# A change to a kernel

A Trainium2 kernel in Tile for eight cores. Each change is traced through the code before it is run; then its result is given, and at the end why.

## The inputs

From the reference program:

~~~python
D_MODEL = 1024
BATCH = 1
SEQ = 512
DEPTH = 2
N_EVEN = (DEPTH + 1) // 2
N_ODD = DEPTH // 2
NORM_EPS = 1e-6
D_FF = 4 * D_MODEL
LRU_WIDTH = D_MODEL // 2
LRU_BLOCKS = 8
LRU_BLOCK = LRU_WIDTH // LRU_BLOCKS
CONV_WIDTH = 4
LRU_C = 8.0
RWKV_WIDTH = D_MODEL // 2
RWKV_HEAD = 64
RWKV_HEADS = RWKV_WIDTH // RWKV_HEAD
DECAY_LORA = 64
AAA_LORA = 64
GATE_LORA = 128
RWKV_LN_EPS = 64e-5
RWKV_COLS = 3 * RWKV_WIDTH + DECAY_LORA + AAA_LORA + GATE_LORA
AB_IN = 2 * LRU_WIDTH + RWKV_COLS
RET_HEADS = 4
RET_QK = D_MODEL
RET_V = 2 * D_MODEL
RET_DK = RET_QK // RET_HEADS
RET_DV = RET_V // RET_HEADS
RET_CHUNK = 128
RET_EPS = 1e-6
ROPE_BASE = 10000.0
RET_IN = 2 * RET_QK + 2 * RET_V
kernel_name = "hybrid_rglru_rwkv7_retention_trunk"
~~~

The reference program's inputs, by name, type and shape, before any split over the cores:

~~~text
x: bfloat16 [1, 512, 1024]
norm_mix_pre: bfloat16 [2, 1024]
norm_mix_post: bfloat16 [2, 1024]
norm_ffn_pre: bfloat16 [2, 1024]
norm_ffn_post: bfloat16 [2, 1024]
ffn_w_in: bfloat16 [2, 1024, 4096]
ffn_w_out: bfloat16 [2, 4096, 1024]
ab_w_in: bfloat16 [1, 1024, 2816]
ab_w_out: bfloat16 [1, 1024, 1024]
lru_conv_w: bfloat16 [1, 4, 512]
lru_conv_b: bfloat16 [1, 512]
lru_wa: bfloat16 [1, 8, 64, 64]
lru_ba: bfloat16 [1, 512]
lru_wx: bfloat16 [1, 8, 64, 64]
lru_bx: bfloat16 [1, 512]
lru_lambda: bfloat16 [1, 512]
rwkv_mu: bfloat16 [1, 1792]
rwkv_w0: bfloat16 [1, 512]
rwkv_w2: bfloat16 [1, 64, 512]
rwkv_a0: bfloat16 [1, 512]
rwkv_a2: bfloat16 [1, 64, 512]
rwkv_g2: bfloat16 [1, 128, 512]
rwkv_k_k: bfloat16 [1, 512]
rwkv_k_a: bfloat16 [1, 512]
rwkv_r_k: bfloat16 [1, 512]
rwkv_ln_w: bfloat16 [1, 512]
rwkv_ln_b: bfloat16 [1, 512]
ret_w_in: bfloat16 [1, 1024, 6144]
ret_w_out: bfloat16 [1, 2048, 1024]
~~~

## The kernel

This version passes the check below. Parts that the changes do not touch are left out, as marked.

~~~python
import numpy as np
import concourse.bass as bass
from concourse import mybir
AF = mybir.ActivationFunctionType
OP = mybir.AluOpType
BF = mybir.dt.bfloat16
F32 = mybir.dt.float32
AX = mybir.AxisListType
RG = [list(range(8))]
ALL = ("core_a", "core_b", "hbm")
try:
    import ml_dtypes
    NPBF = ml_dtypes.bfloat16
except ImportError:
    import jax.numpy as _jnp
    NPBF = _jnp.bfloat16
def input_shard_spec():
    v = (None, ALL)
    return {
        "ffn_w_in": (None, None, ALL),
        "ffn_w_out": (None, ALL, None),
        "lru_conv_w": (None, None, ALL),
# ... lines 23 to 46 left out
    same = (s // 64) == (t // 64)
# ... lines 48 to 57 left out
    cst = np.concatenate([mu_strict, mu_incl, ml_strict, eye, -eye, blk, shup, shdn, cen], axis=1)
    rot = np.concatenate([cos, sin], axis=1)
    return cst.astype(NPBF), rot.astype(NPBF), dm.astype(NPBF)
def kernel(tc, ins, outs):
    nc = tc.nc
    out = outs[0]
    V, S, G, PE = nc.vector, nc.scalar, nc.gpsimd, nc.tensor
# ... lines 65 to 69 left out
    with tc.sbuf_pool(name="sb", bufs=1) as pool, tc.psum_pool(name="ps", bufs=8) as pp:
# ... lines 71 to 73 left out
        def T(shape, dt=F32, tag=None, bufs=1, main=False):
            cnt[0] += 1
            n = tag or ("t%d" % cnt[0])
            return (pool if main else cur[0]).tile(list(shape), dt, name="%s_%d" % (n, cnt[0]), tag=n, bufs=bufs)
        def P(shape=(128, 512), dt=F32):
            cnt[0] += 1
            return pp.tile(list(shape), dt, name="p%d" % cnt[0], tag="ps")
        pid = nc.sync.partition_id()
        pid_a = nc.scalar.partition_id()
        def table(name):
            tc.keep_in_program_order(nc.scalar.preload_act_table_set(name))
        LNEXP, TANH = "natural_log_exp_and_others", "exp_and_others"
# ... lines 86 to 89 left out
        cst = T([128, 1152], BF, main=True)
        MUS, MUI, MLS = cst[:, 0:128], cst[:, 128:256], cst[:, 256:384]
        EYE, NEYE, BLK = cst[:, 384:512], cst[:, 512:640], cst[:, 640:768]
        SHUP, SHDN = cst[:, 768:896], cst[:, 896:1024]
        CEN = cst[:, 1024:1152]
# ... lines 95 to 105 left out
        MR, MK, MV, MDW, MDA, MDG = 13, 14, 15, 16, 17, 18
# ... lines 107 to 117 left out
        def load_w(o, base):
            nc.sync.dma_start(out=abw[:, :, o:o + 64], in_=wsrc[:, :, bass.ds(pid * 64 + base, 64)])
# ... lines 120 to 137 left out
        xo = T([64, 1024], BF)
        nc.sync.dma_start(out=xo[:], in_=ins["x"][0, bass.ds(pid * 64, 64), :])
        abo = T([128, 8, 1024], BF, main=True)
        for hh in range(2):
# ... lines 142 to 149 left out
        def load_ffn(l):
            nc.sync.dma_start(out=fi[l][:], in_=ins["ffn_w_in"][l, :, :].rearrange("(k p) c -> p k c", p=128))
            nc.sync.dma_start(out=fo[l][:], in_=ins["ffn_w_out"][l, :, :].rearrange("(k p) c -> p k c", p=128))
# ... lines 153 to 172 left out
        order.__enter__()
        def warm(n, w=512):
            pw_ = P()
            for i in range(n):
                PE.matmul(pw_[:, 0:w], ones[:], wones[:, 0:w], start=True, stop=True)
# ... lines 178 to 183 left out
        EPS, LNEPS, C15, LQ, LH, TINY = [kc[:, j:j + 1] for j in range(6)]
# ... lines 185 to 196 left out
        junk2 = T([128, 1024], BF)
# ... lines 198 to 223 left out
        for hh in range(2):
# ... lines 225 to 228 left out
        def vc(i):
            return vec[:, i:i + 1]
# ... lines 231 to 246 left out
        def group(col):
            ps = P()
            for kt in range(8):
                for hh in range(2):
                    PE.matmul(ps[hh * 64:hh * 64 + 64, 0:259], abw[:, kt, col:col + 64],
                              xT[:, kt, hh * 256:hh * 256 + 259], start=(kt == 0), stop=(kt == 7))
            return ps
        def mix(ps, mi, dt=F32):
            t1 = T([128, 256], tag="mixt", bufs=3)
            act(t1[:], ps[:, 3:259], AF.Copy, scale=om[:, mi - MR:mi - MR + 1])
            o = T([128, 256], dt)
            V.scalar_tensor_tensor(o[:], ps[:, 2:258], vc(mi), t1[:], OP.mult, OP.add)
            return o
        def half_mm(wi, rhs):
            ps = P()
            for hh in range(2):
                hs = slice(hh * 64, hh * 64 + 64)
                PE.matmul(ps[hs, 0:256], w2[hs, wi, :], rhs[hs, :], start=True, stop=True)
            return ps
        def t2(ap):
            return ap.rearrange("p (j t) -> p j t", j=2)
# ... lines 268 to 270 left out
        for hh in range(2):
# ... lines 272 to 284 left out
        L = T([128, 256])
# ... lines 286 to 313 left out
        for hh in range(2):
# ... lines 315 to 317 left out
            t1 = T([128, 256], tag="mixt", bufs=3)
            act(t1[:], psd[:, 1:257], AF.Copy, scale=om[:, 5:6])
            dg = T([128, 256])
            V.scalar_tensor_tensor(dg[:], psd[:, 0:256], vc(MDG), t1[:], OP.mult, OP.add)
            dgs.append(dg)
            if hh == 0:
                act(eN[:], Lr[:], AF.Exp, scale=-1.0)
                pr = half_mm(2, cvb)
                pi = half_mm(3, cvb)
                Tr = T([128, 256])
                act(Tr[:], pr[:, 0:256], AF.Tanh, scale=0.5, bias=hv[:, BA:BA + 1])
                Ti = T([128, 256])
                act(Ti[:], pi[:, 0:256], AF.Tanh, scale=0.5, bias=hv[:, BX:BX + 1])
                act(dg[:], dg[:], AF.Tanh, scale=0.5)
        act(eX[:], Lx[:], AF.Exp)
        kx = mix(group(64), MK)
        act(eP[:], Lr[:], AF.Exp)
        kk2 = T([128, 256], BF)
        T2 = T([128, 256])
        agt = T([128, 256])
        act(dgs[1][:], dgs[1][:], AF.Tanh, scale=0.5)
        act(kk2[:], kx[:], AF.Square, scale=vc(KK))
        rx = mix(group(0), MR)
        act(T2[:], Tr[:], AF.Tanh, scale=cc[:, 0:1], bias=cc[:, 0:1])
        act(agt[:], ag2[:], AF.Tanh, scale=0.7978845608028654)
        pk = P()
# ... lines 344 to 346 left out
        for hh in range(2):
            G.tensor_scalar(sdg[:, hh * 256:(hh + 1) * 256], dgs[hh][:], 0.5, 0.5, OP.mult, OP.add)
        kkr = T([128, 256])
        V.tensor_scalar(kkr[:], kx[:], vc(KK), None, OP.mult)
# ... lines 351 to 356 left out
        kp = T([128, 256])
        V.tensor_scalar(kp[:], aa[:], vc(KA), oka[:], OP.mult, OP.add)
        V.tensor_tensor(kp[:], kp[:], kx[:], OP.mult)
        gel = T([128, 256])
        V.scalar_tensor_tensor(gel[:], agt[:], 1.0, agx[:], OP.add, OP.mult)
        iu = T([128, 256])
        V.scalar_tensor_tensor(iu[:], Ti[:], 1.0, cva[:], OP.add, OP.mult)
        act(kn[:], kn[:], AF.Ln, scale=float(2.0 ** 30))
        act(kn[:], kn[:], AF.Exp, scale=-0.5, bias=C15)
        kt_ = T([128, 256], BF)
        V.tensor_tensor(kt_[:], kp[:], eN[:], OP.mult)
        ZR = T([128, 2, 2, 128], BF)
        V.tensor_tensor(ZR[:, :, 1, :], t2(rx[:]), t2(eP[:]), OP.mult)
        bt = T([128, 256], BF)
        V.tensor_tensor(bt[:], bf_[:], kn[:], OP.mult)
        V.tensor_tensor(ZR[:, :, 0, :], t2(zf[:]), t2(kn[:]), OP.mult)
        rkb = T([128, 256], BF)
        V.scalar_tensor_tensor(rkb[:], rx[:], vc(RK), kp[:], OP.mult, OP.mult)
        la, lb = T([128, 256]), T([128, 256])
        act(la[:], T2[:], AF.Ln, scale=2.0, bias=TINY)
        act(lb[:], T2[:], AF.Ln, bias=1.0)
        G.tensor_tensor(la[:], la[:], lb[:], OP.subtract)
        aL = T([128, 256])
        act(aL[:], Tr[:], AF.Exp, scale=cc[:, 1:2], bias=cc[:, 1:2])
        psg = P((128, 2, 2, 64))
        for hh in range(2):
            for j in range(2):
                PE.matmul(psg[:, hh, j, :], sdg[:, hh * 256 + j * 128:hh * 256 + (j + 1) * 128], g2[:], start=True, stop=True)
        pt = P((128, 3, 2, 128), BF)
        psv = P((128, 2, 128))
        for j in range(2):
            PE.matmul(psv[:, j, :], vx[:, j * 128:(j + 1) * 128], CEN, start=True, stop=True)
        def tok_t(n, src):
            for j in range(2):
                PE.transpose(pt[:, n, j, :], src[:, j * 128:(j + 1) * 128], EYE)
        tok_t(0, vx)
        warm(12, 128)
        tok_t(2, kt_)
        warm(12, 128)
        tok = T([128, 4, 2, 2, 64], BF)
        act(tok[:, 3].rearrange("p b c d -> p b (c d)"), psv[:], AF.Copy)
        MZR = cst[:, 0:256].rearrange("p (a t) -> p a t", a=2).unsqueeze(1).to_broadcast([128, 2, 2, 128])
        MLB = MLS.unsqueeze(1).to_broadcast([128, 2, 128])
        BT = T([128, 2, 2, 2, 128], BF)
        KT = T([128, 2, 2, 2, 128], BF)
        A0_ = T([128, 2, 2, 128], BF)
        psB, psK, psA = [P((128, 2, 2, 128)) for _ in range(2)], [P((128, 2, 2, 128)) for _ in range(2)], [P((128, 2, 128)) for _ in range(2)]
        def pair_mm(dst, lhs, rhs):
            for j in range(2):
                for hh in range(2):
                    hs = slice(hh * 64, hh * 64 + 64)
                    js = slice(j * 128, j * 128 + 128)
                    PE.matmul(dst[hh][:, j], lhs(hs, js, j), rhs(hs, js, j), start=True, stop=True)
        pair_mm(psB, lambda hs, js, j: bt[hs, js], lambda hs, js, j: ZR[hs, j, :, :])
        pair_mm(psA, lambda hs, js, j: ZR[hs, j, 0, :], lambda hs, js, j: bt[hs, js])
        pair_mm(psK, lambda hs, js, j: kt_[hs, js], lambda hs, js, j: ZR[hs, j, :, :])
        tok_t(1, bt)
        act(tok[:, 0:3].rearrange("p a b c d -> p (a b c d)"), pt[:].rearrange("p a b c -> p (a b c)"), AF.Copy)
        MUB = MUS.unsqueeze(1).to_broadcast([128, 2, 128])
        MIB = MUI.unsqueeze(1).to_broadcast([128, 2, 128])
        for hh in range(2):
            V.tensor_tensor(BT[:, hh, :, 0, :], psB[hh][:, :, 0, :], MUB, OP.mult)
            V.tensor_tensor(A0_[:, hh], psA[hh][:], MLB, OP.mult)
        for hh in range(2):
            V.tensor_tensor(KT[:, hh], psK[hh][:], MZR, OP.mult)
        for hh in range(2):
            V.tensor_tensor(BT[:, hh, :, 1, :], psB[hh][:, :, 1, :], MIB, OP.mult)
        D = T([128, 4])
        dd = T([128, 4])
        V.tensor_tensor(dd[:, 1:4], Lm[:, 1:4], Lm[:, 0:3], OP.subtract)
        le = T([128, 2], F32)
        V.tensor_tensor(le[:, 0:1], L[:, 255:256], Lm[:, 3:4], OP.subtract)
        leh = T([128, 2], BF)
        V.tensor_copy(leh[:, 0:1], le[:, 0:1])
        V.tensor_tensor(le[:, 1:2], le[:, 0:1], leh[:, 0:1], OP.subtract)
        V.tensor_copy(leh[:, 1:2], le[:, 1:2])
        psX = [P((128, 2, 128)) for _ in range(2)]
        X = [T([128, 2, 128], BF, tag="X%d" % hh, bufs=2) for hh in range(2)]
        def evac_x(hh, dst):
            act(dst, psX[hh][:], AF.Copy)
        AT = [BT[:, hh, :, 0, :] for hh in range(2)]
        AN = [A0_[:, hh] for hh in range(2)]
        for p in range(6):
            nAT, nAN = [], []
            if p < 5:
                for hh in range(2):
                    pn = P((128, 2, 2, 128))
                    for j in range(2):
                        PE.matmul(pn[:, 0, j, :], AN[hh][:, j], AT[hh][:, j], start=True, stop=True)
                        PE.matmul(pn[:, 1, j, :], AT[hh][:, j], AN[hh][:, j], start=True, stop=True)
                    ap_ = T([128, 2, 2, 128], BF, tag="pow%d" % hh, bufs=2)
                    if hh == 0:
                        V.tensor_copy(ap_[:], pn[:])
                    else:
                        act(ap_[:], pn[:], AF.Copy)
                    nAT.append(ap_[:, 0])
                    nAN.append(ap_[:, 1])
            if p == 0:
                for hh in range(2):
                    hs = slice(hh * 64, hh * 64 + 64)
                    for j in range(2):
                        PE.matmul(psX[hh][:, j, 0:64], ZR[hs, j, 0, :], NEYE[hs, hh * 64:hh * 64 + 64], start=(j == 0), stop=True, skip_group_check=True)
                        PE.matmul(psX[hh][:, j, 64:128], KT[:, hh, j, 0, :], tok[:, 3, j, hh, :], start=False, stop=True, skip_group_check=True)
            for hh in range(2):
                evac_x(hh, X[hh][:])
            for hh in range(2):
                for j in range(2):
                    PE.matmul(psX[hh][:, j, :], AT[hh][:, j], X[hh][:, j], start=False, stop=True, skip_group_check=True)
            warm(2, 128)
            X = [T([128, 2, 128], BF, tag="X%d" % hh, bufs=2) for hh in range(2)]
            AT, AN = nAT, nAN
            if p == 0:
                psb = P((128, 2, 2))
                for j in range(2):
                    PE.matmul(psb[:, j, :], rkb[:, j * 128:(j + 1) * 128], BLK[:, 0:128:64], start=True, stop=True)
                pl = P()
                PE.matmul(pl[:, 0:1], SHUP, leh[:, 0:1], start=True, stop=False)
                PE.matmul(pl[:, 0:1], SHUP, leh[:, 1:2], start=False, stop=True)
                V.tensor_tensor(dd[:, 0:1], pl[:, 0:1], Lm[:, 0:1], OP.add)
                bon = T([128, 2, 2])
                V.tensor_copy(bon[:], psb[:])
                bv = T([128, 2, 2, 64])
                G.tensor_tensor(bv[:], tok[:, 0].rearrange("p j h c -> p h j c"),
                                bon[:].rearrange("p j h -> p h j").unsqueeze(3).to_broadcast([128, 2, 2, 64]), OP.mult)
                G.tensor_tensor(bv[:].rearrange("p h j c -> p (h j) c"), bv[:].rearrange("p h j c -> p (h j) c"),
                                lnwb[:, 1, :].unsqueeze(1).to_broadcast([128, 4, 64]), OP.add)
                gw = T([128, 2, 2, 64])
                V.tensor_tensor(gw[:].rearrange("p h j c -> p (h j) c"), psg[:].rearrange("p h j c -> p (h j) c"),
                                lnwb[:, 0, :].unsqueeze(1).to_broadcast([128, 4, 64]), OP.mult)
                act(la[:], la[:], AF.Exp, scale=0.5, bias=LQ)
                dr = T([128, 256])
                G.tensor_tensor(dr[:], la[:], iu[:], OP.mult)
            if p == 1:
                act(D[:], dd[:], AF.Exp)
                hl = T([128, 256])
                V.tensor_tensor_scan(hl[0:64, :], aL[0:64, :], dr[0:64, :], 0.0, OP.mult, OP.add)
                hb_ = T([128, 2], BF)
                hb32 = T([128, 1])
                V.memset(hb_[64:128, :], 0.0)
                V.tensor_copy(hb_[0:64, 0:1], hl[0:64, 255:256])
                V.tensor_tensor(hb32[0:64, :], hl[0:64, 255:256], hb_[0:64, 0:1], OP.subtract)
                V.tensor_copy(hb_[0:64, 1:2], hb32[0:64, :])
            if p == 2:
                gb = T([128, 2, 2, 64], BF)
                V.tensor_tensor(gb[:], psg[:], bv[:], OP.mult)
            if p == 3:
                pse = P()
                PE.matmul(pse[:, 0:1], SHUP, hb_[:, 0:1], start=True, stop=False)
                PE.matmul(pse[:, 0:1], SHUP, hb_[:, 1:2], start=False, stop=True)
                hi = T([128, 1])
                V.tensor_copy(hi[64:128, :], pse[64:128, 0:1])
                V.tensor_tensor_scan(hl[64:128, :], aL[64:128, :], dr[64:128, :], hi[64:128, 0:1], OP.mult, OP.add)
                yab = T([128, 256], BF)
                G.tensor_tensor(yab[:], hl[:], gel[:], OP.mult)
                p0f = pay0[:].rearrange("p s t -> p (s t)")
                G.tensor_copy(p0f[0:64, 0:256], yab[0:64, :])
        for hh in range(2):
            evac_x(hh, X[hh][:])
        pxo = P((128, 8, 64), BF)
        for kt in range(8):
            PE.transpose(pxo[:, kt, :], xo[:, kt * 128:(kt + 1) * 128], EYE[0:64, 0:64])
        V.tensor_copy(h[:], pxo[:])
        psh = P()
        PE.matmul(psh[:, 0:256], SHDN, yab[:], start=True, stop=True)
        V.tensor_copy(p0f[0:64, 256:512], psh[0:64, 0:256])
        psM = [P((128, 4, 64)) for _ in range(2)]
        psN = [P((128, 4, 64)) for _ in range(2)]
        fresh = set()
        for c in range(7):
            hh, j, ch = c // 4, (c // 2) % 2, c % 2
            ts_ = slice(ch * 64, ch * 64 + 64)
            d = c + 1
            dh = slice((d // 4) * 64, (d // 4) * 64 + 64)
            new = (ch, d // 4) not in fresh
            fresh.add((ch, d // 4))
            PE.matmul(psN[ch][dh, d % 4, :], tok[ts_, 1, j, hh, :], X[hh][ts_, j, 64:128], start=new, stop=False, skip_group_check=True)
            PE.matmul(psN[ch][dh, d % 4, :], tok[ts_, 2, j, hh, :], tok[ts_, 3, j, hh, :], start=False, stop=(c == 0), skip_group_check=True)
        for c in range(1, 7):
            hh, j, ch = c // 4, (c // 2) % 2, c % 2
            ts_ = slice(ch * 64, ch * 64 + 64)
            sh = slice(hh * 64, hh * 64 + 64)
            PE.matmul(psM[ch][sh, c % 4, :], X[hh][ts_, j, 0:64], tok[ts_, 1, j, hh, :], start=(c in (1, 2, 4, 5)), stop=False, skip_group_check=True)
            PE.matmul(psM[ch][sh, c % 4, :], EYE[ts_, ts_], EYE[ts_, ts_], start=False, stop=True, skip_group_check=True)
        MT = T([128, 4, 64], BF)
        act(MT[0:64, 1:4:2, :], psM[1][0:64, 1:4:2, :], AF.Copy)
        act(MT[0:64, 2, :], psM[0][0:64, 2, :], AF.Copy)
        act(MT[64:128, 0:3:2, :], psM[0][64:128, 0:3:2, :], AF.Copy)
        act(MT[64:128, 1, :], psM[1][64:128, 1, :], AF.Copy)
        St = T([128, 4, 64], BF)
        V.tensor_scalar(St[0:64, 1, :], psN[0][0:64, 1, :], D[0:64, 1:2], None, OP.mult)
        psE = P((128, 2, 128))
        for j in range(2):
            for hh in range(2):
                hs = slice(hh * 64, hh * 64 + 64)
                PE.matmul(psE[hs, j, :], X[hh][:, j, 0:64], BT[:, hh, j, 1, :], start=True, stop=True)
        ET = T([128, 2, 128], BF)
        V.tensor_tensor(ET[:], psE[:], ZR[:, :, 1, :], OP.add)
        psY = [P((128, 2, 64)) for _ in range(2)]
        for hh in range(2):
            for j in range(2):
                PE.matmul(psY[hh][:, j, :], BT[:, hh, j, 1, :], X[hh][:, j, 64:128], start=(j == 0), stop=False, skip_group_check=True)
                PE.matmul(psY[hh][:, j, :], KT[:, hh, j, 1, :], tok[:, 3, j, hh, :], start=False, stop=True, skip_group_check=True)
        def state_y(c):
            hh, j, ch = c // 4, (c // 2) % 2, c % 2
            hs = slice(hh * 64, hh * 64 + 64)
            PE.matmul(psY[hh][ch * 64:ch * 64 + 64, j, :], ET[hs, j, ch * 64:ch * 64 + 64], St[hs, c % 4, :], start=False, stop=True, skip_group_check=True)
        yv = T([128, 2, 2])
        ysq = T([128, 2, 2, 64])
        yt = T([128, 2, 2, 64], BF)
        pyt = [P((128, 256)) for _ in range(2)]
        def finish_a(hh):
            act(ysq[:, hh, 0, :], psY[hh][:, 0, :], AF.Square, accum_out=yv[:, hh, 0:1])
            act(ysq[:, hh, 1, :], psY[hh][:, 1, :], AF.Square, accum_out=yv[:, hh, 1:2])
            act(yv[:, hh, :], yv[:, hh, :], AF.Ln, scale=1.0 / 64, bias=LNEPS)
            act(yv[:, hh, :], yv[:, hh, :], AF.Exp, scale=-0.5)
            for j in range(2):
                V.scalar_tensor_tensor(yt[:, hh, j, :], psY[hh][:, j, :], yv[:, hh, j:j + 1], gw[:, hh, j, :], OP.mult, OP.mult)
        def finish_gb(hh):
            for j in range(2):
                PE.matmul(pyt[hh][64:128, j * 128:(j + 1) * 128], gb[:, hh, j, :], EYE, start=(j == 0), stop=False, skip_group_check=True)
        def finish_b(hh):
            for j in range(2):
                PE.matmul(pyt[hh][64:128, j * 128:(j + 1) * 128], yt[:, hh, j, :], EYE, start=False, stop=True, skip_group_check=True)
            V.tensor_copy(p0f[64:128, hh * 256:hh * 256 + 256], pyt[hh][64:128, :])
        finish_gb(0)
        finish_gb(1)
        for c in range(0, 7):
            d = c + 1
            ch = c % 2
            sh = slice((c // 4) * 64, (c // 4) * 64 + 64)
            dh = slice((d // 4) * 64, (d // 4) * 64 + 64)
            if c > 0:
                PE.matmul(psN[ch][dh, d % 4, :], MT[sh, c % 4, :], St[sh, c % 4, :], start=False, stop=True, skip_group_check=True)
                state_y(c)
                warm(3, 128)
                V.tensor_scalar(St[dh, d % 4, :], psN[ch][dh, d % 4, :], D[dh, d % 4:d % 4 + 1], None, OP.mult)
            if c == 3:
                finish_a(0)
        state_y(7)
        finish_a(1)
        finish_b(0)
        finish_b(1)
        order.__exit__(None, None, None)
        order = tc.manual_schedule(engines={mybir.EngineType.Activation, mybir.EngineType.PE, mybir.EngineType.DVE})
        order.__enter__()
        def a2a(dst, src):
            with tc.collective(replica_groups=RG, shared_outs=[dst], sems=1) as co:
                (recv,) = co.sems
                inc = co.remote_dma_broadcast_einops(dst, src, remote_sem=recv, rearrange="R P S F -> S P R F")
                co.wait_inc(recv, inc, acquire=[dst])
        def allgather(*pairs):
            dsts = [d for d, _ in pairs]
            with tc.collective(replica_groups=RG, shared_outs=dsts, sems=len(pairs)) as co:
                incs = [co.remote_dma_broadcast_einops(d, s, remote_sem=sem, repeat="R P F -> S P R F")
                        for (d, s), sem in zip(pairs, co.sems)]
                for d, sem, inc in zip(dsts, co.sems, incs):
                    co.wait_inc(sem, inc, acquire=[d])
        class Exchange:
            def __init__(self, dsts):
                self.dsts = dsts
                self.cm = tc.collective(replica_groups=RG, shared_outs=dsts, sems=len(dsts))
                self.co = self.cm.__enter__()
                self.sems = list(self.co.sems)
                self.inc = {}
            def a2a(self, i, src):
                self.inc[i] = self.co.remote_dma_broadcast_einops(self.dsts[i], src, remote_sem=self.sems[i], rearrange="R P S F -> S P R F")
            def ag(self, i, src):
                self.inc[i] = self.co.remote_dma_broadcast_einops(self.dsts[i], src, remote_sem=self.sems[i], repeat="R P F -> S P R F")
            def wait(self):
                for i, inc in self.inc.items():
                    self.co.wait_inc(self.sems[i], inc, acquire=[self.dsts[i]])
                self.cm.__exit__(None, None, None)
        def flat(ap):
            return ap.rearrange("p k t -> p (k t)")
        def bc(g, n):
            return g.unsqueeze(2).to_broadcast([128, g.shape[1], n])
        def rowb(r, k):
            return r.unsqueeze(1).to_broadcast([128, k, r.shape[1]])
        HV = [slice(0, 4), slice(4, 8)]
        HT = [slice(0, 32), slice(32, 64)]
        def hg_old(g):
            o = T([128, 8, 64], F32, tag="hgo", bufs=1)
            G.tensor_tensor(o[:], h[:], bc(g, 64), OP.mult)
            return o
        def rstd(ps, w, sl=None):
            r = T([128, w], F32, tag="r%d" % w, bufs=2)
            act(r[:], ps, AF.Ln, scale=1.0 / 1024, bias=EPS)
            act(r[:], r[:], AF.Exp, scale=-0.5)
            return r
        def post_send(pm, gpost, l, hgo):
            gg = T([128, 8], F32, tag="gg", bufs=2)
# ... lines 648 to 650 left out
            for q in range(2):
                sq = T([128, 4, 64], BF, tag="sq%d" % q, bufs=2)
                act(sq[:], pm[q][:], AF.Square)
                V.tensor_tensor(tg[:, HV[q], :], pm[q][:], bc(gg[:, HV[q]], 64), OP.mult)
                for k in range(4):
# ... lines 656 to 658 left out
            for q in range(2):
                V.tensor_tensor(tg[:, :, HT[q]], tg[:, :, HT[q]], rowb(r[:, HT[q]], 8), OP.mult)
                hg = T([128, 8, 32], BF, tag="hg%d" % q, bufs=2)
                V.tensor_tensor(hg[:], tg[:, :, HT[q]], hgo[:, :, HT[q]], OP.add)
                d = T([128, 8, 8, 32], BF, tag="hT%d" % q, bufs=2)
                hT.append(d)
                pairs.append((d[:].rearrange("p r k t -> p r (k t)"), flat(hg[:])))
            allgather(*pairs)
            for q in range(2):
# ... lines 668 to 672 left out
        class FFN:
            def __init__(self, l, hT):
                self.l, self.hT = l, hT
                self.hid = [T([128, 4, 256], BF, tag="hid%d" % q) for q in range(2)]
                self.pm = [None, None]
                self.rc = [[], []]
            def inp(self, q, mts):
                for mt in mts:
                    pb = P((128, 256))
                    for kt in range(8):
                        PE.matmul(pb[:].rearrange("p (r t) -> p r t", r=8), fi[self.l][:, kt, mt * 128:(mt + 1) * 128], self.hT[q][:, :, kt, :],
                                  start=(kt == 0), stop=(kt == 7))
                    rl = T([128, 256], BF, tag="rl", bufs=2)
                    act(rl[:], pb[:], AF.Relu)
                    V.tensor_tensor(self.hid[q][:, mt, :], rl[:], rl[:], OP.mult)
# ... lines 688 to 700 left out
            def out(self, q, pairs, sends=None):
                l, hid = self.l, self.hid[q]
                for pr_ in pairs:
                    if pr_ % 2 == 0:
                        self.pay = T([128, 8, 4, 32], BF, tag="pay%d%d" % (q, pr_ // 2))
                    po = P((128, 2, 256))
                    for kt in range(4):
                        for c in range(2):
                            ct = pr_ * 2 + c
                            PE.matmul(po[:, c, :], fo[l][:, kt, ct * 128:(ct + 1) * 128], hid[:, kt, :],
                                      start=(kt == 0 and c == 0), stop=(kt == 3), skip_group_check=True)
                    src = po[:].rearrange("p c (s t) -> p c s t", s=8)
                    dst = self.pay[:, :, (pr_ % 2) * 2:(pr_ % 2) * 2 + 2, :].rearrange("p s c t -> p c s t")
                    if pr_ % 2 == 0:
                        act(dst, src, AF.Copy)
                    else:
                        V.tensor_copy(dst, src)
                        src = self.pay[:].rearrange("p s c t -> p s (c t)")
                        if sends is None:
                            rc = T([128, 8, 4, 32], BF, tag="rcv%d%d" % (q, pr_ // 2))
                            a2a(rc[:].rearrange("p r c t -> p r (c t)"), src)
                            self.rc[q].append(rc)
                        else:
                            sends(pr_ // 2, src)
            def exchange(self, extra):
                self.rc[1] = [T([128, 8, 4, 32], BF, tag="rcv1%d" % i) for i in range(2)]
                return Exchange([rc[:].rearrange("p r c t -> p r (c t)") for rc in self.rc[1]] + [extra])
            def sum(self, q):
                pm = P((128, 8, 32))
                for i, rc in enumerate(self.rc[q]):
                    for rr in range(8):
                        PE.matmul(pm[:, HV[i], :], EYE, rc[:, rr, :, :], start=(i == 0 and rr == 0), stop=(rr == 7), skip_group_check=True)
                self.pm[q] = pm
            def sq1(self, q, gpost):
                self.s1 = T([128, 8, 32], BF, tag="s1", bufs=2)
                act(self.s1[:], self.pm[q][:], AF.Square)
                self.t = T([128, 8, 32], F32, tag="pt", bufs=2)
                V.tensor_tensor(self.t[:], self.pm[q][:], bc(gpost, 32), OP.mult)
            def mm1(self, q):
                ps = P((128, 32))
                for i in range(2):
                    PE.matmul(ps[:], ones[0:1, :], self.ex[:, i, HT[q]], start=(i == 0), stop=False)
                for k in range(8):
                    PE.matmul(ps[:], ones[:], self.s1[:, k, :], start=False, stop=(k == 7))
                r = T([128, 32], F32, tag="r32", bufs=2)
                act(r[:], ps[:], AF.Ln, scale=1.0 / 1024)
                act(r[:], r[:], AF.Exp, scale=-0.5)
                V.tensor_tensor(self.t[:], self.t[:], rowb(r[:], 8), OP.mult)
        def ret_sq(q):
            s2 = T([128, 8, 32], BF, tag="s1", bufs=2)
            act(s2[:], h[:, :, HT[q]], AF.Square)
            hg1 = T([128, 8, 32], F32, tag="pt", bufs=2)
            V.tensor_tensor(hg1[:], h[:, :, HT[q]], bc(gv[:, 0, 1, :], 32), OP.mult)
            return s2, hg1
        def ret_mm(q, s2, hg1):
            ps = P((128, 32))
            for k in range(8):
                PE.matmul(ps[:], ones[:], s2[:, k, :], start=(k == 0), stop=(k == 7))
            r1 = rstd(ps[:], 32)
            hn = T([128, 8, 32], BF, tag="hg%d" % q, bufs=2)
            V.tensor_tensor(hn[:], hg1[:], rowb(r1[:], 8), OP.mult)
            return hn
        def recv_h(q):
            return T([128, 8, 8, 32], BF, tag="hT%d" % q, bufs=2)
        def rkt(d):
            return d[:].rearrange("p r k t -> p r (k t)")
        m0_cm.__exit__(None, None, None)
        m1_cm = tc.sbuf_pool(name="m1", bufs=1, reuse_waits="tile")
        cur[0] = m1_cm.__enter__()
        rc0 = T([128, 8, 64], BF)
        a2a(rc0[:], pay0[:])
        hgo = hg_old(gv[:, 2, 0, :])
        warm(10, 128)
        pm0 = [P((128, 4, 64)) for _ in range(2)]
        for ct in range(8):
            for r in range(8):
                PE.matmul(pm0[ct // 4][:, ct % 4, :], abo[:, r, ct * 128:(ct + 1) * 128], rc0[:, r, :], start=(ct % 4 == 0 and r == 0), stop=(r == 7), skip_group_check=True)
        hT = post_send(pm0, gv[:, 1, 0, :], 0, hgo)
        warm(10)
        F = FFN(0, hT)
        F.inp(0, range(4))
# ... lines 782 to 787 left out
        F.mm1(0)
        V.tensor_tensor(h[:, :, HT[0]], h[:, :, HT[0]], F.t[:], OP.add)
        hT1 = [recv_h(0), None]
        X = F.exchange(rkt(hT1[0]))
# ... lines 792 to 801 left out
        def feat(w, q, pm=None, ts=(0, 1)):
            pm = pm or P((128, 2, 256))
            for t in ts:
                for kt in range(8):
                    PE.matmul(pm[:, t, :].rearrange("p (r t) -> p r t", r=8), rw[:, kt, w, t * 128:(t + 1) * 128], hT1[q][:, :, kt, :],
                              start=(kt == 0 and t == 0), stop=(kt == 7), skip_group_check=True)
            return pm
        def rotary(pm, q, o):
            cs = slice(q * 256, q * 256 + 256)
            s = T([128, 2, 256], BF, tag="rs", bufs=2)
            act(s[:], pm[:], AF.Copy)
            mc = T([128, 2, 256], BF, tag="rmc", bufs=1)
            ms = T([128, 2, 256], BF, tag="rms", bufs=1)
            V.tensor_tensor(mc[:], s[:], rowb(cosb[:, cs], 2), OP.mult)
            V.tensor_tensor(ms[:], s[:], rowb(sinb[:, cs], 2), OP.mult)
            V.tensor_tensor(o[:, 0, cs], mc[:, 0, :], ms[:, 1, :], OP.subtract)
            V.tensor_tensor(o[:, 1, cs], mc[:, 1, :], ms[:, 0, :], OP.add)
        def vfeat(q, pv_, g):
            for kt in range(8):
                for u in range(4):
                    PE.matmul(pv_[u * 32:u * 32 + 32, g, :], hT1[q][:, g * 4 + u, kt, :], rw[:, kt, 2, :], start=(kt == 0), stop=(kt == 7),
                              skip_group_check=True, tile_position=(0, u * 32))
        def gate(pm, q):
            cs = slice(q * 256, q * 256 + 256)
            tg = T([128, 2, 256], F32, tag="tg", bufs=2)
            act(tg[:], pm[:], AF.Tanh, scale=0.5)
            V.scalar_tensor_tensor(sg[:, :, cs], tg[:], 1.0, pm[:], OP.add, OP.mult)
        pq = feat(0, 0)
        rotary(pq, 0, q_)
# ... lines 831 to 833 left out
        F.mm1(1)
        V.tensor_tensor(h[:, :, HT[1]], h[:, :, HT[1]], F.t[:], OP.add)
        s2 = ret_sq(1)
        feat(1, 0, pk_, (1,))
# ... lines 838 to 860 left out
        def own(ap, g):
            return ap.rearrange("p (h o) -> p h o", h=2)[:, :, g * 128:(g + 1) * 128]
# ... lines 863 to 876 left out
        def grp(ap, g):
            return ap.rearrange("p (h r t) -> p r h t", h=2, r=8)[:, g * 4:g * 4 + 4]
# ... lines 879 to 916 left out
        F = FFN(1, hT)
# ... lines 918 to 926 left out
        def finish(q):
            hb = T([128, 8, 32], BF, tag="hb", bufs=2)
            V.tensor_tensor(hb[:], h[:, :, HT[q]], F.t[:], OP.add)
            return hb
        def rows_out(q, hb):
            pf = P((128, 256), BF)
            for k in range(8):
                ps_ = slice((k // 2) * 32, (k // 2) * 32 + 32)
                PE.transpose(pf[ps_, (k % 2) * 128:(k % 2) * 128 + 128], hb[:, k, :], EYE, tile_position=(0, (k // 2) * 32))
            of = T([128, 256], BF, tag="of%d" % q)
            act(of[:], pf[:], AF.Copy)
            return of
        og = [T([128, 8, 256], BF, tag="og%d" % q) for q in range(2)]
        def store(q):
            for k in range(4):
                nc.sync.dma_start(out=outv[q, k], in_=og[q][k * 32:k * 32 + 32, :, :])
        X = F.exchange(og[0][:])
# ... lines 944 to 952 left out
        of = rows_out(1, finish(1))
# ... lines 954 to 958 left out
~~~

## The check

Each version is built for the chip and then run in the instruction-level simulator with its race detector on. The run must end, and the outputs must be finite and agree with the reference within bounds. A version can fail by a data race, a semaphore race, a deadlock, NaN or inf, wrong values, a read of memory that it has not written, or a refusal by the build. The simulator fills memory that was never written with NaN and refuses most reads of bytes that still belong to an earlier tile. Tile gives a tile its slot at its first write; tiles of one tag take their slots in the order in which the code first writes them, while other ready work may be reordered; a deadlock over slots is found when the kernel is built. The race detector takes semaphore waits and drains, with what follows from them, as order. Queue order serves between TensorE's matmuls and transposes, except in the row-tile case below; on another engine it does not order a compute instruction's write after an earlier compute instruction's read, whatever the distance. It also counts as data races, when nothing orders them, two engines on one PSUM bank and 32-partition quadrant, reads included; two matmuls from different row tiles of one tiling mode into one bank and quadrant; and two Pool instructions in which different Q7 cores both read or both write the same 16 partitions, the cores being counted from each operand's start partition. A wait on an engine's compute instruction covers its earlier compute instructions. Most reads of SBUF or PSUM bytes last written under another tensor's name are refused, padding included.

## Change 1, to the kernel above

~~~diff
--- before.py
+++ after.py
@@ -382,6 +382,10 @@
         for hh in range(2):
             for j in range(2):
                 PE.matmul(psg[:, hh, j, :], sdg[:, hh * 256 + j * 128:hh * 256 + (j + 1) * 128], g2[:], start=True, stop=True)
+        pxo = P((128, 8, 64), BF)
+        for kt in range(8):
+            PE.transpose(pxo[:, kt, :], xo[:, kt * 128:(kt + 1) * 128], EYE[0:64, 0:64])
+        warm(14, 128)
         pt = P((128, 3, 2, 128), BF)
         psv = P((128, 2, 128))
         for j in range(2):
@@ -390,12 +394,12 @@
             for j in range(2):
                 PE.transpose(pt[:, n, j, :], src[:, j * 128:(j + 1) * 128], EYE)
         tok_t(0, vx)
-        warm(12, 128)
+        warm(18, 128)
         tok_t(2, kt_)
-        warm(12, 128)
+        warm(6, 128)
         tok = T([128, 4, 2, 2, 64], BF)
         act(tok[:, 3].rearrange("p b c d -> p b (c d)"), psv[:], AF.Copy)
-        MZR = cst[:, 0:256].rearrange("p (a t) -> p a t", a=2).unsqueeze(1).to_broadcast([128, 2, 2, 128])
+        act(h[:], pxo[:], AF.Copy)
         MLB = MLS.unsqueeze(1).to_broadcast([128, 2, 128])
         BT = T([128, 2, 2, 2, 128], BF)
         KT = T([128, 2, 2, 2, 128], BF)
@@ -411,16 +415,17 @@
         pair_mm(psA, lambda hs, js, j: ZR[hs, j, 0, :], lambda hs, js, j: bt[hs, js])
         pair_mm(psK, lambda hs, js, j: kt_[hs, js], lambda hs, js, j: ZR[hs, j, :, :])
         tok_t(1, bt)
-        act(tok[:, 0:3].rearrange("p a b c d -> p (a b c d)"), pt[:].rearrange("p a b c -> p (a b c)"), AF.Copy)
         MUB = MUS.unsqueeze(1).to_broadcast([128, 2, 128])
         MIB = MUI.unsqueeze(1).to_broadcast([128, 2, 128])
         for hh in range(2):
             V.tensor_tensor(BT[:, hh, :, 0, :], psB[hh][:, :, 0, :], MUB, OP.mult)
             V.tensor_tensor(A0_[:, hh], psA[hh][:], MLB, OP.mult)
         for hh in range(2):
-            V.tensor_tensor(KT[:, hh], psK[hh][:], MZR, OP.mult)
+            V.tensor_tensor(KT[:, hh, :, 0, :], psK[hh][:, :, 0, :], MUB, OP.mult)
+        raw = junk2[:].rearrange("p (a b c d) -> p a b c d", a=2, b=2, c=2)
         for hh in range(2):
-            V.tensor_tensor(BT[:, hh, :, 1, :], psB[hh][:, :, 1, :], MIB, OP.mult)
+            act(raw[:, 0, hh], psB[hh][:, :, 1, :], AF.Copy)
+        act(raw[:, 1, 0], psK[0][:, :, 1, :], AF.Copy)
         D = T([128, 4])
         dd = T([128, 4])
         V.tensor_tensor(dd[:, 1:4], Lm[:, 1:4], Lm[:, 0:3], OP.subtract)
@@ -432,40 +437,57 @@
         V.tensor_copy(leh[:, 1:2], le[:, 1:2])
         psX = [P((128, 2, 128)) for _ in range(2)]
         X = [T([128, 2, 128], BF, tag="X%d" % hh, bufs=2) for hh in range(2)]
-        def evac_x(hh, dst):
-            act(dst, psX[hh][:], AF.Copy)
-        AT = [BT[:, hh, :, 0, :] for hh in range(2)]
-        AN = [A0_[:, hh] for hh in range(2)]
-        for p in range(6):
-            nAT, nAN = [], []
-            if p < 5:
-                for hh in range(2):
-                    pn = P((128, 2, 2, 128))
-                    for j in range(2):
-                        PE.matmul(pn[:, 0, j, :], AN[hh][:, j], AT[hh][:, j], start=True, stop=True)
-                        PE.matmul(pn[:, 1, j, :], AT[hh][:, j], AN[hh][:, j], start=True, stop=True)
-                    ap_ = T([128, 2, 2, 128], BF, tag="pow%d" % hh, bufs=2)
-                    if hh == 0:
-                        V.tensor_copy(ap_[:], pn[:])
-                    else:
-                        act(ap_[:], pn[:], AF.Copy)
-                    nAT.append(ap_[:, 0])
-                    nAN.append(ap_[:, 1])
-            if p == 0:
-                for hh in range(2):
-                    hs = slice(hh * 64, hh * 64 + 64)
-                    for j in range(2):
-                        PE.matmul(psX[hh][:, j, 0:64], ZR[hs, j, 0, :], NEYE[hs, hh * 64:hh * 64 + 64], start=(j == 0), stop=True, skip_group_check=True)
-                        PE.matmul(psX[hh][:, j, 64:128], KT[:, hh, j, 0, :], tok[:, 3, j, hh, :], start=False, stop=True, skip_group_check=True)
-            for hh in range(2):
-                evac_x(hh, X[hh][:])
+        A = {(hh, j): (BT[:, hh, j, 0, :], A0_[:, hh, j]) for hh in range(2) for j in range(2)}
+        levels = [A]
+        def square(p, order_, engines):
+            nxt = {}
+            for hh, j in order_:
+                at, an = levels[p][hh, j]
+                pn = P((128, 2, 128))
+                n = 2 if p < 4 else 1
+                PE.matmul(pn[:, 0, :], an, at, start=True, stop=True)
+                if n == 2:
+                    PE.matmul(pn[:, 1, :], at, an, start=True, stop=True)
+                t = T([128, 2, 128], BF, tag="pow%d%d" % (hh, j), bufs=3)
+                if engines[hh, j]:
+                    act(t[:, 0:n], pn[:, 0:n], AF.Copy)
+                else:
+                    V.tensor_copy(t[:, 0:n], pn[:, 0:n])
+                nxt[hh, j] = (t[:, 0, :], t[:, 1, :])
+            levels.append(nxt)
+        def evac_x(hh, on_act=True):
+            t = T([128, 2, 128], BF, tag="X%d" % hh, bufs=2)
+            if on_act:
+                act(t[:], psX[hh][:], AF.Copy)
+            else:
+                V.tensor_copy(t[:], psX[hh][:])
+            X[hh] = t
+        def apply(p):
             for hh in range(2):
                 for j in range(2):
-                    PE.matmul(psX[hh][:, j, :], AT[hh][:, j], X[hh][:, j], start=False, stop=True, skip_group_check=True)
-            warm(2, 128)
-            X = [T([128, 2, 128], BF, tag="X%d" % hh, bufs=2) for hh in range(2)]
-            AT, AN = nAT, nAN
-            if p == 0:
+                    PE.matmul(psX[hh][:, j, :], levels[p][hh, j][0], X[hh][:, j], start=False, stop=True, skip_group_check=True)
+        X = [None, None]
+        HJ = [(0, 0), (0, 1), (1, 0), (1, 1)]
+        HJ2 = [(0, 1), (0, 0), (1, 1), (1, 0)]
+        square(0, HJ, {k: k[0] == 0 for k in HJ})
+        act(raw[:, 1, 1], psK[1][:, :, 1, :], AF.Copy)
+        for hh in range(2):
+            hs = slice(hh * 64, hh * 64 + 64)
+            for j in range(2):
+                PE.matmul(psX[hh][:, j, 0:64], ZR[hs, j, 0, :], NEYE[hs, hh * 64:hh * 64 + 64], start=(j == 0), stop=True, skip_group_check=True)
+                PE.matmul(psX[hh][:, j, 64:128], KT[:, hh, j, 0, :], tok[:, 3, j, hh, :], start=False, stop=True, skip_group_check=True)
+        for p in range(1, 5):
+            square(p, HJ2, {k: k[1] == 0 for k in HJ})
+            for hh in range(2):
+                evac_x(hh)
+            if p == 1:
+                act(tok[:, 0:3].rearrange("p a b c d -> p (a b c d)"), pt[:].rearrange("p a b c -> p (a b c)"), AF.Copy)
+                G.tensor_tensor(BT[:, 0, :, 1, :], raw[:, 0, 0], MIB, OP.mult)
+                G.tensor_tensor(BT[:, 1, :, 1, :], raw[:, 0, 1], MIB, OP.mult)
+                G.tensor_tensor(KT[:, 0, :, 1, :], raw[:, 1, 0], MIB, OP.mult)
+                G.tensor_tensor(KT[:, 1, :, 1, :], raw[:, 1, 1], MIB, OP.mult)
+            apply(p - 1)
+            if p == 1:
                 psb = P((128, 2, 2))
                 for j in range(2):
                     PE.matmul(psb[:, j, :], rkb[:, j * 128:(j + 1) * 128], BLK[:, 0:128:64], start=True, stop=True)
@@ -486,7 +508,7 @@
                 act(la[:], la[:], AF.Exp, scale=0.5, bias=LQ)
                 dr = T([128, 256])
                 G.tensor_tensor(dr[:], la[:], iu[:], OP.mult)
-            if p == 1:
+            if p == 2:
                 act(D[:], dd[:], AF.Exp)
                 hl = T([128, 256])
                 V.tensor_tensor_scan(hl[0:64, :], aL[0:64, :], dr[0:64, :], 0.0, OP.mult, OP.add)
@@ -496,10 +518,10 @@
                 V.tensor_copy(hb_[0:64, 0:1], hl[0:64, 255:256])
                 V.tensor_tensor(hb32[0:64, :], hl[0:64, 255:256], hb_[0:64, 0:1], OP.subtract)
                 V.tensor_copy(hb_[0:64, 1:2], hb32[0:64, :])
-            if p == 2:
+            if p == 3:
                 gb = T([128, 2, 2, 64], BF)
                 V.tensor_tensor(gb[:], psg[:], bv[:], OP.mult)
-            if p == 3:
+            if p == 4:
                 pse = P()
                 PE.matmul(pse[:, 0:1], SHUP, hb_[:, 0:1], start=True, stop=False)
                 PE.matmul(pse[:, 0:1], SHUP, hb_[:, 1:2], start=False, stop=True)
@@ -510,92 +532,127 @@
                 G.tensor_tensor(yab[:], hl[:], gel[:], OP.mult)
                 p0f = pay0[:].rearrange("p s t -> p (s t)")
                 G.tensor_copy(p0f[0:64, 0:256], yab[0:64, :])
-        for hh in range(2):
-            evac_x(hh, X[hh][:])
-        pxo = P((128, 8, 64), BF)
-        for kt in range(8):
-            PE.transpose(pxo[:, kt, :], xo[:, kt * 128:(kt + 1) * 128], EYE[0:64, 0:64])
-        V.tensor_copy(h[:], pxo[:])
-        psh = P()
-        PE.matmul(psh[:, 0:256], SHDN, yab[:], start=True, stop=True)
-        V.tensor_copy(p0f[0:64, 256:512], psh[0:64, 0:256])
+        for p in (4, 5):
+            evac_x(0)
+            evac_x(1, False)
+            apply(p)
+        evac_x(0)
+        evac_x(1, False)
         psM = [P((128, 4, 64)) for _ in range(2)]
         psN = [P((128, 4, 64)) for _ in range(2)]
+        MT = T([128, 4, 64], BF)
+        St = T([128, 4, 64], BF)
         fresh = set()
-        for c in range(7):
-            hh, j, ch = c // 4, (c // 2) % 2, c % 2
-            ts_ = slice(ch * 64, ch * 64 + 64)
+        def chunk(c):
+            ch = c % 2
+            return c // 4, (c // 2) % 2, ch, slice(ch * 64, ch * 64 + 64), slice((c // 4) * 64, (c // 4) * 64 + 64)
+        def map_n(c):
+            hh, j, ch, ts_, sh = chunk(c)
             d = c + 1
-            dh = slice((d // 4) * 64, (d // 4) * 64 + 64)
+            dh = chunk(d)[4] if d < 8 else None
             new = (ch, d // 4) not in fresh
             fresh.add((ch, d // 4))
             PE.matmul(psN[ch][dh, d % 4, :], tok[ts_, 1, j, hh, :], X[hh][ts_, j, 64:128], start=new, stop=False, skip_group_check=True)
             PE.matmul(psN[ch][dh, d % 4, :], tok[ts_, 2, j, hh, :], tok[ts_, 3, j, hh, :], start=False, stop=(c == 0), skip_group_check=True)
-        for c in range(1, 7):
-            hh, j, ch = c // 4, (c // 2) % 2, c % 2
-            ts_ = slice(ch * 64, ch * 64 + 64)
-            sh = slice(hh * 64, hh * 64 + 64)
+        def map_m(c):
+            hh, j, ch, ts_, sh = chunk(c)
             PE.matmul(psM[ch][sh, c % 4, :], X[hh][ts_, j, 0:64], tok[ts_, 1, j, hh, :], start=(c in (1, 2, 4, 5)), stop=False, skip_group_check=True)
             PE.matmul(psM[ch][sh, c % 4, :], EYE[ts_, ts_], EYE[ts_, ts_], start=False, stop=True, skip_group_check=True)
-        MT = T([128, 4, 64], BF)
-        act(MT[0:64, 1:4:2, :], psM[1][0:64, 1:4:2, :], AF.Copy)
-        act(MT[0:64, 2, :], psM[0][0:64, 2, :], AF.Copy)
-        act(MT[64:128, 0:3:2, :], psM[0][64:128, 0:3:2, :], AF.Copy)
-        act(MT[64:128, 1, :], psM[1][64:128, 1, :], AF.Copy)
-        St = T([128, 4, 64], BF)
-        V.tensor_scalar(St[0:64, 1, :], psN[0][0:64, 1, :], D[0:64, 1:2], None, OP.mult)
+        def step(c):
+            hh, j, ch, ts_, sh = chunk(c)
+            dh, d = chunk(c + 1)[4], c + 1
+            if c > 0:
+                PE.matmul(psN[ch][dh, d % 4, :], MT[sh, c % 4, :], St[sh, c % 4, :], start=False, stop=True, skip_group_check=True)
+            act(St[dh, d % 4, :], psN[ch][dh, d % 4, :], AF.Copy, scale=D[dh, d % 4:d % 4 + 1])
         psE = P((128, 2, 128))
-        for j in range(2):
-            for hh in range(2):
-                hs = slice(hh * 64, hh * 64 + 64)
-                PE.matmul(psE[hs, j, :], X[hh][:, j, 0:64], BT[:, hh, j, 1, :], start=True, stop=True)
         ET = T([128, 2, 128], BF)
-        V.tensor_tensor(ET[:], psE[:], ZR[:, :, 1, :], OP.add)
         psY = [P((128, 2, 64)) for _ in range(2)]
-        for hh in range(2):
+        def e_mm():
+            for j in range(2):
+                for hh in range(2):
+                    hs = slice(hh * 64, hh * 64 + 64)
+                    PE.matmul(psE[hs, j, :], X[hh][:, j, 0:64], BT[:, hh, j, 1, :], start=True, stop=True)
+            V.tensor_tensor(ET[:], psE[:], ZR[:, :, 1, :], OP.add)
+        def y_mm(hh):
             for j in range(2):
                 PE.matmul(psY[hh][:, j, :], BT[:, hh, j, 1, :], X[hh][:, j, 64:128], start=(j == 0), stop=False, skip_group_check=True)
                 PE.matmul(psY[hh][:, j, :], KT[:, hh, j, 1, :], tok[:, 3, j, hh, :], start=False, stop=True, skip_group_check=True)
         def state_y(c):
-            hh, j, ch = c // 4, (c // 2) % 2, c % 2
-            hs = slice(hh * 64, hh * 64 + 64)
-            PE.matmul(psY[hh][ch * 64:ch * 64 + 64, j, :], ET[hs, j, ch * 64:ch * 64 + 64], St[hs, c % 4, :], start=False, stop=True, skip_group_check=True)
+            hh, j, ch, ts_, hs = chunk(c)
+            PE.matmul(psY[hh][ts_, j, :], ET[hs, j, ts_], St[hs, c % 4, :], start=False, stop=True, skip_group_check=True)
         yv = T([128, 2, 2])
         ysq = T([128, 2, 2, 64])
         yt = T([128, 2, 2, 64], BF)
-        pyt = [P((128, 256)) for _ in range(2)]
-        def finish_a(hh):
-            act(ysq[:, hh, 0, :], psY[hh][:, 0, :], AF.Square, accum_out=yv[:, hh, 0:1])
-            act(ysq[:, hh, 1, :], psY[hh][:, 1, :], AF.Square, accum_out=yv[:, hh, 1:2])
-            act(yv[:, hh, :], yv[:, hh, :], AF.Ln, scale=1.0 / 64, bias=LNEPS)
-            act(yv[:, hh, :], yv[:, hh, :], AF.Exp, scale=-0.5)
-            for j in range(2):
+        def fin_sq(hh, j, on_act=False):
+            if on_act:
+                act(ysq[:, hh, j, :], psY[hh][:, j, :], AF.Square, accum_out=yv[:, hh, j:j + 1])
+            else:
+                yc = T([128, 64], tag="yc", bufs=2)
+                V.tensor_copy(yc[:], psY[hh][:, j, :])
+                V.scalar_tensor_tensor(ysq[:, hh, j, :], psY[hh][:, j, :], 1.0, yc[:], OP.mult, OP.mult, accum_out=yv[:, hh, j:j + 1])
+        def fin_n(hh, j0, j1):
+            act(yv[:, hh, j0:j1], yv[:, hh, j0:j1], AF.Ln, scale=1.0 / 64, bias=LNEPS)
+            act(yv[:, hh, j0:j1], yv[:, hh, j0:j1], AF.Exp, scale=-0.5)
+            for j in range(j0, j1):
                 V.scalar_tensor_tensor(yt[:, hh, j, :], psY[hh][:, j, :], yv[:, hh, j:j + 1], gw[:, hh, j, :], OP.mult, OP.mult)
-        def finish_gb(hh):
+        def fin_t(hh, j):
+            js = slice(j * 128, (j + 1) * 128)
+            PE.matmul(pyt[hh][64:128, js], yt[:, hh, j, :], EYE, start=False, stop=True, skip_group_check=True)
+            V.tensor_copy(p0f[64:128, hh * 256 + j * 128:hh * 256 + j * 128 + 128], pyt[hh][64:128, js])
+        def gb_mm(hh):
             for j in range(2):
                 PE.matmul(pyt[hh][64:128, j * 128:(j + 1) * 128], gb[:, hh, j, :], EYE, start=(j == 0), stop=False, skip_group_check=True)
-        def finish_b(hh):
-            for j in range(2):
-                PE.matmul(pyt[hh][64:128, j * 128:(j + 1) * 128], yt[:, hh, j, :], EYE, start=False, stop=True, skip_group_check=True)
-            V.tensor_copy(p0f[64:128, hh * 256:hh * 256 + 256], pyt[hh][64:128, :])
-        finish_gb(0)
-        finish_gb(1)
-        for c in range(0, 7):
-            d = c + 1
-            ch = c % 2
-            sh = slice((c // 4) * 64, (c // 4) * 64 + 64)
-            dh = slice((d // 4) * 64, (d // 4) * 64 + 64)
-            if c > 0:
-                PE.matmul(psN[ch][dh, d % 4, :], MT[sh, c % 4, :], St[sh, c % 4, :], start=False, stop=True, skip_group_check=True)
-                state_y(c)
-                warm(3, 128)
-                V.tensor_scalar(St[dh, d % 4, :], psN[ch][dh, d % 4, :], D[dh, d % 4:d % 4 + 1], None, OP.mult)
-            if c == 3:
-                finish_a(0)
+        map_n(0)
+        step(0)
+        map_n(1)
+        map_m(1)
+        map_m(3)
+        act(MT[0:64, 1:4:2, :], psM[1][0:64, 1:4:2, :], AF.Copy)
+        map_n(2)
+        map_m(2)
+        V.tensor_copy(MT[0:64, 2, :], psM[0][0:64, 2, :])
+        step(1)
+        for c in (3, 4, 5, 6):
+            map_n(c)
+        e_mm()
+        y_mm(0)
+        step(2)
+        state_y(1)
+        for c in (4, 6, 5):
+            map_m(c)
+        V.tensor_copy(MT[64:128, 0:3:2, :], psM[0][64:128, 0:3:2, :])
+        V.tensor_copy(MT[64:128, 1, :], psM[1][64:128, 1, :])
+        step(3)
+        state_y(2)
+        fin_sq(0, 0)
+        y_mm(1)
+        psh = P()
+        PE.matmul(psh[:, 0:256], SHDN, yab[:], start=True, stop=True)
+        step(4)
+        state_y(3)
+        fin_sq(0, 1)
+        act(p0f[0:64, 256:512], psh[0:64, 0:256], AF.Copy)
+        pyt = [P((128, 256)) for _ in range(2)]
+        gb_mm(0)
+        warm(3, 128)
+        step(5)
+        state_y(4)
+        gb_mm(1)
+        fin_n(0, 0, 2)
+        warm(2, 128)
+        step(6)
+        state_y(5)
+        fin_sq(1, 0)
+        for j in range(2):
+            fin_t(0, j)
+        warm(3, 128)
+        state_y(6)
         state_y(7)
-        finish_a(1)
-        finish_b(0)
-        finish_b(1)
+        fin_sq(1, 1, True)
+        fin_n(1, 0, 2)
+        warm(14, 128)
+        fin_t(1, 0)
+        fin_t(1, 1)
         order.__exit__(None, None, None)
         order = tc.manual_schedule(engines={mybir.EngineType.Activation, mybir.EngineType.PE, mybir.EngineType.DVE})
         order.__enter__()
@@ -770,7 +827,7 @@
         rc0 = T([128, 8, 64], BF)
         a2a(rc0[:], pay0[:])
         hgo = hg_old(gv[:, 2, 0, :])
-        warm(10, 128)
+        warm(24, 128)
         pm0 = [P((128, 4, 64)) for _ in range(2)]
         for ct in range(8):
             for r in range(8):
~~~

### Trace

1. Hunks in order.
- Hunk 1: the `pxo` transposes move ahead of `pt`, and `warm(14, 128)` is added.
- Hunk 2: warm counts change. `MZR` goes, and `act(h[:], pxo[:], AF.Copy)` replaces the later V copy.
- Hunk 3: the copy of `pt` to `tok[:, 0:3]` leaves. `KT` plane 0 is masked by V. Plane 1 of `psB`/`psK` goes through `raw`, a view of `junk2`.
- Hunk 4: the power loop becomes `square`/`evac_x`/`apply`, with tags `pow%d%d` (bufs=3) and `X%d` (bufs=2). G masks plane 1.
- Hunks 5 to 7: the side work moves by one trip.
- Hunk 8: the state chain is interleaved, with `St` on ACT, a new `fin_sq` with tag `yc`, and `pyt` taken later.
- Hunk 9: one warm count changes.

2. Does `pxo` have its sources? `xo` is DMA-loaded and `EYE` is in `cst`, both far above. `pxo` is 8*64*2 = 1024 bytes, one bank. `h` is read by `hg_old` only later. ACT reads PSUM and writes SBUF legally.

3. The `raw` shape: 2*2*2*128 = 1024 elements, so d=128. `raw[:, 0, hh]` is [128, 2, 128], as is `psB[hh][:, :, 1, :]`. All four planes are written by ACT before G reads them: (0,0), (0,1), (1,0), then (1,1) after `square(0)`. G touches only SBUF (`raw`, `cst`, `BT`, `KT`), which is required since GPSIMD has no PSUM port, as the Trainium skill's PSUM page states. All G operands start at partition 0, so no Q7 core crosses another's partitions. `junk2`'s earlier users are left out; the bytes keep that tensor's name.

4. Eight PSUM slots: does `pt`, now held to p=1, close a cycle?
- At `pair_mm`, `psg`, `pt`, two `psB`, two `psA` and two `psK` make exactly 8. `pxo` and `psv` must be released, and their ACT copies precede; the warm tiles end with their own matmuls.
- `square(0)` takes 4. By then `psB` (V, then ACT `raw`), `psA` and `psK[0]` are released by instructions ahead of the `pn` copies in both queues. Held are `psg`, `pt` and `psK[1]`, leaving 5.
- `psX` takes 2. The ACT copies of (0,0) and (0,1) and then `raw[:, 1, 1]` need no later PE work.
- `square(1)` finds `psg`, `pt` and two `psX` held, and 4 slots left for its 4 tiles. The copies do not wait on anything behind them. `pt` goes at p=1 before `psb`/`pl`. No cycle appears.

5. The levels. `levels[0]` is `A`, and `square(p)` reads `levels[p]` and appends `levels[p+1]`. Trips: `square(0)`, then p=1 squares to `levels[2]` and applies 0; p=3 applies 2; p=4 squares with n=1 and applies 3. Then `for p in (4, 5)` applies 4 and 5. Six applications match the old loop. The unwritten `t[:, 1, :]` of level 5 is never an operand, because `apply` takes `[0]` and `square(5)` does not exist.

6. Could a `pow` slot be retaken too soon? Level 4, made at p=3, takes level 1's slot, last read by `apply(1)` at p=2. Level 5 at p=4 takes level 2's, last read by `apply(2)` at p=3. For `X%d` the third tile at p=3 follows `apply(0)`. The two `X` tiles at the old line are never written, so take no slot.

7. `psX` accumulation: only the ZR matmul with j=0 has `start`. Columns of j=1 find clear bits and overwrite, then everything adds. Evacuations only read.

8. Late PSUM tiles. First writes run `psN[0]`, `psN[1]`, `psM[1]`, `psM[0]`, `psE`, `psY[0]`, `psY[1]`, `psh`: 8 after the last `evac_x` frees `psX`. `psg` went at p=3 and `pse` at p=4. `pyt[0]` needs one back; `psE` and `psM` have their V or ACT readers ahead of `fin_sq(0, 0)`. `psh` is released by ACT after `step(4)`, whose matmul precedes `pyt`. It closes.

9. Row tiles: is the interleaving of `map_n` and `step` ordered? `map_n` uses rows `ts_` (ch), `step` uses rows `sh` (hh).
- Bank `psN[1]`, partitions 0-63: `map_n(1)` from rows 64-127, `step(1)` from rows 0-63. `step(1)` waits for `MT[0:64, 1:4:2]`, and that ACT copy waits on `map_m(3)`, behind `map_n(1)` on PE. The wait covers it.
- Bank `psN[1]`, 64-127: `map_n(3)`, `map_n(5)` from rows 64; `step(3)` from rows 0. `step(3)` waits for `St` index 3, from ACT after `step(2)`'s matmul, issued after all of `map_n`. `step(5)` follows through `St` from `step(4)`.
- Bank `psN[0]`, 64-127: `map_n(4)`, `map_n(6)` from rows 0, `step(4)` and `step(6)` from rows 64, again behind `St`.
- `psM[ch]` is always fed from rows ch, and `psY[hh]` by half-row matmuls only from rows hh.

10. Flags and indices in the new order. `map_m` runs 1, 3, 2, 4, 6, 5: starts at 1 and 2 for the lower half, 4 and 5 for the upper, each ahead of its no-start partner. `fresh` gives starts at `map_n` 0, 1, 3, 4; the zero region is a bank by the written quadrants, so halves do not clear each other. `step(0)` writes `St[0:64, 1]`, `step(3)` writes `St[64:128, 0]`, `step(6)` writes `St[64:128, 3]`, which `state_y(7)` reads. Each `MT` entry precedes its `step`.

11. Output. `fin_sq(0, 0)` follows `state_y(1)`, `fin_sq(0, 1)` follows `state_y(3)`, `fin_sq(1, 0)` follows `state_y(5)`, and `fin_sq(1, 1, True)` follows `state_y(7)`; chunk 0 has zero state. `y_mm(1)` precedes `state_y(4)`. The V form has `psY` as its only PSUM input, with `yc` in SBUF, because the Trainium skill's PSUM page says a second PSUM tensor input reads as zeros. Does `accum_out` on `scalar_tensor_tensor` sum? The skill knows accumulator outputs on VectorE but does not say which operation this builder picks; this remains the residual risk. `p0f` is covered: rows 64-127 in four pieces by `fin_t`, rows 0-63 by G and ACT.

12. Space: the `pow` tiles go from 4 KiB to 6 KiB per partition and `yc` adds 512 bytes; the total cannot be formed from the printed lines.

13. Weighing: no certain fault on any schedule. The riskiest new access is `step(1)` into `psN[1]` from another row tile, closed by `act(MT[0:64, 1:4:2, :], psM[1][0:64, 1:4:2, :], AF.Copy)`. After it comes the accumulator form in `fin_sq`, which would give a build refusal or wrong values. A pass is the forecast.

Verdict before the run: it passes the check (chance of passing: 81 in 100).

### Result

The version passed the check.

## Why change 1 passed

A near version failed with a data race:

~~~text
concourse.bass_interp.WorkerRaceCondition: Worker process crashed during simulation: 1 (exit code 1), 2 (exit code 1), 3 (exit code 1), 4 (exit code 1), 5 (exit code 1), 6 (exit code 1), 7 (exit code 1), 8 (exit code 1)
[cut]
~~~

From that version to this one:

~~~diff
--- before.py
+++ after.py
@@ -605,13 +605,15 @@
         map_n(0)
         step(0)
+        map_n(1)
         map_m(1)
         map_m(3)
         act(MT[0:64, 1:4:2, :], psM[1][0:64, 1:4:2, :], AF.Copy)
-        map_n(1)
+        map_n(2)
         map_m(2)
         V.tensor_copy(MT[0:64, 2, :], psM[0][0:64, 2, :])
         step(1)
+        for c in (3, 4, 5, 6):
+            map_n(c)
         e_mm()
-        map_n(2)
         y_mm(0)
         step(2)
@@ -621,10 +623,7 @@
         V.tensor_copy(MT[64:128, 0:3:2, :], psM[0][64:128, 0:3:2, :])
         V.tensor_copy(MT[64:128, 1, :], psM[1][64:128, 1, :])
-        map_n(3)
         step(3)
         state_y(2)
         fin_sq(0, 0)
-        for c in (4, 5, 6):
-            map_n(c)
         y_mm(1)
         psh = P()
~~~

The rule comes from the check's text and the PSUM page: TensorE writes from different row tiles of one tiling mode into one bank and quadrant need a wait or an explicit drain between them; queue order does not serve. `map_n(c)` works from rows `ts_`, set by `c % 2`; `step(c)` from rows `sh`, set by `c // 4`.

The weak place is `step(1)` (rows 0-63) after `map_n(1)` (rows 64-127), both into `psN[1][0:64, 2, :]`. Here `map_n(1)` stands ahead of `map_m(3)`. The copy `act(MT[0:64, 1:4:2, :], psM[1][0:64, 1:4:2, :], AF.Copy)` waits on `map_m(3)`, hence on everything earlier on PE, and `step(1)` waits on that copy. The loop `for c in (3, 4, 5, 6):` puts the remaining maps ahead of `step(2)`; `step(3)` and later steps wait through `St` on it.

The near version ran `map_n(1)` after that copy's producers, so `step(1)` had no wait covering it. Likewise `map_n(3)` stood directly before `step(3)`, and `map_n(4)` and `map_n(6)` came after the matmul that `step(4)` depended on. `WorkerRaceCondition` names no pair in the printed part; `map_n(1)` against `step(1)` is likely the first.

On a chip. No chip run of this version is shown, and a pass in the simulator leaves that open.

The trace in hindsight. The forecast was right. Step 9 decided it, naming both row tiles and the wait through `MT` and `St`; the near version's race lies in just those lines.

Step 1 is false: "Hunks 5 to 7", "Hunk 8" and "Hunk 9". The diff has eight hunks: 5 and 6 move the side work, 7 holds the state chain, 8 the last warm count.

Step 11 left the `accum_out` form as a guess; the passing run settles that this build accepts it and the values agree. Step 12 left the total open; the build found space. Step 2 on `h` and step 3 on earlier users of `junk2` rested on left-out lines. No second fault was named.

To carry over. When half-row matmuls that share a PSUM bank are interleaved, list the input rows of every writer per bank and quadrant, and for each change of rows within one tiling mode find a wait on a PE compute instruction issued at or after the earlier write, or an explicit drain between the two.
